# A change to a kernel

A Trainium2 kernel in Tile for eight cores. Each change is traced through the code before it is run; then its result is given, and at the end why.

## The inputs

From the reference program:

~~~python
D_MODEL = 1024
BATCH = 1
SEQ = 256
DEPTH = 2
HEAD_DIM = 64
A_GROUPS = 4
A_CHUNK = 128
A_GROUP_DIM = 128
A_WIDTH = A_GROUPS * A_GROUP_DIM
B_PATTERNS = ((128, 1), (512, 4), (2048, 16))
B_GROUPS = len(B_PATTERNS)
B_HEADS_PER_GROUP = 4
B_WIDTH = B_GROUPS * B_HEADS_PER_GROUP * HEAD_DIM
B_OUT = B_HEADS_PER_GROUP * HEAD_DIM
B_QBLOCK = 128
C_HEADS = 8
C_WIDTH = C_HEADS * HEAD_DIM
C_QBLOCK = 128
N_BRANCH = 3
SPLIT_A = 2 * A_WIDTH
SPLIT_B = SPLIT_A + 3 * B_WIDTH
SPLIT_C = SPLIT_B + 3 * C_WIDTH
IN_COLS = SPLIT_C + N_BRANCH * D_MODEL
D_FF = 2816
EPS = 1e-6
kernel_name = "hybrid_gated_gmlp_dilated_stickbreaking_block"
_first_inputs = setup_float32
_narrow_inputs = setup_float32
~~~

## The kernel

This version passes the check below. Parts that the changes do not touch are left out, as marked.

~~~python
from concourse import mybir, bass
BF = mybir.dt.bfloat16
F32 = mybir.dt.float32
I32 = mybir.dt.int32
ALU = mybir.AluOpType
ACT = mybir.ActivationFunctionType
AX = mybir.AxisListType
EPS = 1e-6
NEG = -1e30
SA, SB, SC = 1024, 3328, 4864
M8 = ("core_a", "core_b", "hbm")
def input_shard_spec():
    spec = {}
    for g in ("ffn1_post_g", "mix_pre_g", "mix_post_g", "ffn2_pre_g", "ffn2_post_g",
              "a_ln_g", "a_ln_b"):
        spec[g] = (None, M8)
    for w in ("ffn1_wo", "ffn2_wo", "w_pa", "w_pb", "w_pc", "w_o"):
        spec[w] = (None, None, M8)
    spec["a_ws"] = (None, ("core_a", "core_b"), None, None)
    spec["a_bs"] = (None, ("core_a", "core_b"), None)
    return spec
def kernel(tc, ins, outs):
    nc = tc.nc
    out = outs[0]
    pid = nc.partition_id()
    with tc.sbuf_pool(name="sb", bufs=1) as pool, tc.sbuf_pool(name="wk", bufs=2) as wk, \
            tc.psum_pool(name="ps", bufs=1) as pp:
        Body(tc, nc, ins, out, pid, pool, wk, pp).run()
class Body:
    def __init__(s, tc, nc, ins, out, pid, pool, wk, pp):
        s.tc, s.nc, s.ins, s.out, s.pid, s.pool, s.wk, s.pp = tc, nc, ins, out, pid, pool, wk, pp
        s.n, s.bi, s.kept, s.live = 0, 5, {}, []
        s.chunks = []
        s.gs2 = s.T([1, 4], F32, 'gs2')
        s.gsb = s.T([1, 8], BF, 'gsb')
    def T(s, shape, dt, name):
        return s.pool.tile(shape, dt, name=name)
    def W(s, shape, dt, tag):
        s.n += 1
        return s.wk.tile(shape, dt, name=f"{tag}_{s.n}", tag=tag, bufs=2 if tag in ("gs", "th", "pp", "aa", "xt", "xg", "xn", "V2", "Rc", "q", "gg") else 1)
    def bank(s, dt=F32, keep=False):
        s.n += 1
        while True:
            s.bi = (s.bi + 1) % 6
            if s.bi not in s.kept.values():
                break
        b = s.pp.tile([128, 512 if dt == F32 else 1024], dt, name=f"bk_{s.n}", tag=f"bk{s.bi}", bufs=1)
        if keep:
            s.kept[id(b)] = s.bi
            s.live.append(b)
        return b
    def free(s, *banks):
        for b in banks:
            del s.kept[id(b)]
    def sc(s, dt=F32):
        s.n += 1
        return s.pp.tile([128, 1024 if dt == F32 else 2048], dt, name=f"sc_{s.n}", tag="sc", bufs=1)
    def load_ffn(s, l, f):
        s.stage = 3 * l + f - (f == 1)
        nc, pid = s.nc, s.pid
        wi, wo = s.ins[f"ffn{f}_wi"], s.ins[f"ffn{f}_wo"]
        g = s.pool.tile([128, 8, 352], BF, name=f"wg{f}{l}", tag="wg", bufs=3)
        u = s.pool.tile([128, 8, 352], BF, name=f"wu{f}{l}", tag="wu", bufs=3)
        o = s.pool.tile([128, 8, 3, 128], BF, name=f"wo{f}{l}", tag="wo", bufs=3)
        def wic(dst, h, off):
            ks = slice(2 * h, 2 * h + 2)
            s.add(0.55, lambda: nc.sync.dma_start(out=dst[:, ks], in_=wi[l, 256 * h:256 * h + 256, bass.ds(pid * 352 + off, 352)].rearrange("(k p) c -> p k c", p=128)))
# ... lines 68 to 71 left out
        def woc(h):
            s.add(0.78, lambda: nc.sync.dma_start(out=o[:, 4 * h:4 * h + 4, 0:2], in_=wv[4 * h:4 * h + 4, 0:256].rearrange("r (p j) c -> p r (j c)", j=2)))
        def woe(h):
            s.add(0.55, lambda: nc.sync.dma_start(out=o[0:96, 4 * h:4 * h + 4, 2], in_=wv[4 * h:4 * h + 4, 256:352].rearrange("r p c -> p r c")))
# ... lines 76 to 81 left out
    def load_mix(s, l):
        s.stage = 3 * l + 1
        nc, pid, ins = s.nc, s.pid, s.ins
        w = s.pool.tile([128, 8, 1280], BF, name=f"win{l}", tag="win", bufs=1)
        src = ins["w_in"]
        def col(dst, base, n):
            s.add(0.73, lambda: nc.sync.dma_start(out=w[:, :, dst:dst + n], in_=src[l, :, bass.ds(base, n)].rearrange("(k p) c -> p k c", p=128)))
        def colh(dst, base, n, h):
            s.add(0.73, lambda: nc.sync.dma_start(out=w[:, 4 * h:4 * h + 4, dst:dst + n], in_=src[l, 512 * h:512 * h + 512, bass.ds(base, n)].rearrange("(k p) c -> p k c", p=128)))
        hd = (pid // 2) * 64
# ... lines 92 to 115 left out
        wo = s.T([128, 8, 128], BF, f"wom{l}")
# ... lines 117 to 119 left out
        return w, wac, wb, wo
    def add(s, cost, fn):
        s.chunks.append((s.stage, cost, fn))
    def need(s, stage):
        while s.chunks and s.chunks[0][0] <= stage + .01:
            s.chunks.pop(0)[2]()
    def pump(s, us, gate=None, hops=1):
        if not s.chunks or us <= 0:
            return
        if gate is not None:
            d = s.gs2[0:1, 0:1] if gate.dtype == F32 else s.gsb[0:1, 0:1]
            s.nc.sync.dma_start(out=d, in_=gate)
            if hops > 1:
                s.nc.sync.dma_start(out=s.gs2[0:1, 2:3] if gate.dtype == F32 else s.gsb[0:1, 4:5], in_=d)
        while s.chunks and us >= s.chunks[0][1] / 2:
            us -= s.chunks[0][1]
            s.chunks.pop(0)[2]()
    GN = ("ffn1_pre_g", "mix_pre_g", "ffn2_pre_g", "ffn1_post_g", "mix_post_g", "ffn2_post_g")
    def setup(s):
        nc, ins = s.nc, s.ins
# ... lines 140 to 142 left out
        for t in range(2):
            nc.sync.dma_start(out=s.xs[:, t], in_=ins["x"][0, 128 * t:128 * t + 128, :])
        nc.scalar.dma_start(out=g8[:], in_=ins["ffn1_pre_g"][0, :].rearrange("(k p) -> k p", k=8))
        s.pump(4.4)
        s.gr = s.T([1, 6, 2, 128], BF, "gr")
        nc.sync.dma_start(out=s.gr[:, 0], in_=ins[s.GN[0]][:, bass.ds(s.pid * 128, 128)].rearrange("(o l) c -> o l c", o=1))
        for i in range(1, 6):
            nc.sync.dma_start(out=s.gr[:, i], in_=ins[s.GN[i]][:, :].rearrange("(o l) c -> o l c", o=1))
        s.gl = s.T([1, 2, 64], BF, "gl")
        nc.sync.dma_start(out=s.gl[:], in_=ins["a_ln_g"][:, :].rearrange("(o l) c -> o l c", o=1))
        s.ws = s.T([128, 2, 128], BF, "ws")
        nc.sync.dma_start(out=s.ws[:], in_=ins["a_ws"][:, 0].rearrange("l t q -> t l q"))
        s.wb2 = s.T([2, 2, 128], BF, "wb2")
        nc.sync.dma_start(out=s.wb2[1:2], in_=ins["a_bs"][:, 0].rearrange("(o l) c -> o l c", o=1))
        s.zb = s.T([128, 512], BF, "zb")
        nc.vector.memset(s.zb[:], 0.0)
        s.lb2 = s.T([2, 2, 64], BF, "lb2")
        nc.vector.memset(s.lb2[:], 1.0)
        nc.sync.dma_start(out=s.lb2[0:1], in_=ins["a_ln_b"][:, :].rearrange("(o l) c -> o l c", o=1))
        s.pump(4.1)
        s.onesf = s.T([128, 128], F32, "onesf")
# ... lines 164 to 170 left out
        s.mh = s.T([128, 2], F32, "mh")
        nc.vector.memset(s.mh[:], -0.5)
        s.idb = s.T([128, 128], BF, "idb")
        nc.vector.tensor_copy(s.idb[:], s.idf[:])
        b = s.bank()
        for _ in range(5):
# ... lines 177 to 192 left out
        s.pre, s.post, s.pn = (s.T([128, 6, 128], F32, n) for n in ("pre", "post", "pn"))
        s.g8 = g8
    def gain_rows(s, g):
# ... lines 196 to 198 left out
        for l in range(2):
# ... lines 200 to 202 left out
            else:
                nc.scalar.copy(dst, b[:, 128 * l:128 * l + 128])
    def setup2a(s):
        nc = s.nc
        s.bm = s.T([128, 3, 256], BF, "bmx")
        vp = nc.vector.partition_id()
        s.x = s.T([128, 2, 128], F32, "x0")
        nc.vector.tensor_copy(s.x[:], s.xs[:, :, bass.ds(vp * 128, 128)])
        s.qb = vp % 2
        s.qoff = s.qb * 128
        for i, g in enumerate((0, 2, 1)):
            nc.vector.tensor_copy(s.bm[:, i], s.bc[:, g, bass.ds(128 - s.qoff, 256)])
        s.wm = s.T([128, 2, 128], BF, "wm")
        for l in range(2):
            nc.gpsimd.affine_select(out=s.wm[:, l], in_=s.ws[:, l], pattern=[[-1, 128]], compare_op=ALU.is_ge, fill=0.0, base=0, channel_multiplier=1)
    def setup2b(s, step):
        nc = s.nc
        if step == 0:
            for g in (3, 1):
                s.gain_rows(g)
            s.wT = s.T([128, 2, 128], BF, "wT")
            b = s.bank(BF)
            for l in range(2):
                nc.tensor.transpose(b[:, 128 * l:128 * l + 128], s.wm[:, l], s.idb[:])
            nc.vector.tensor_copy(s.wT[:], b[:, 0:256])
            for i in (0, 3):
                nc.gpsimd.tensor_tensor(out=s.pn[:, i], in0=s.post[:, i], in1=s.pre[:, i + 1], op=ALU.mult)
        elif step == 1:
            for g in (4, 2):
                s.gain_rows(g)
            b = s.bank()
            nc.tensor.matmul(b[0:1, 0:256], lhsT=s.onesb[:, 0:1], rhs=s.wT[:], start=True, stop=True)
            nc.scalar.copy(s.wb2[0:1], b[0:1, 0:256])
            for i in (1, 4):
                nc.gpsimd.tensor_tensor(out=s.pn[:, i], in0=s.post[:, i], in1=s.pre[:, i + 1], op=ALU.mult)
        else:
            for g in (0, 5):
                s.gain_rows(g)
            s.ga, s.ab = s.T([128, 2, 64], F32, "ga"), s.T([128, 2, 64], F32, "ab")
            b = s.bank()
            nc.tensor.matmul(b[:, 0:128], lhsT=s.onesb[0:1, :], rhs=s.gl[0:1].rearrange("o l c -> o (l c)"), start=True, stop=True)
            nc.scalar.mul(s.ga[:], b[:, 0:128], 0.5)
            b = s.bank()
            for l in range(2):
                nc.tensor.matmul(b[:, 64 * l:64 * l + 64], lhsT=s.wb2[:, l], rhs=s.lb2[:, l], start=True, stop=True)
            nc.scalar.mul(s.ab[:], b[:, 0:128], 0.5)
            nc.gpsimd.tensor_tensor(out=s.pn[:, 2], in0=s.post[:, 2], in1=s.pre[:, 3], op=ALU.mult)
    def warm(s, n, ev):
        nc = s.nc
        b = s.bank()
        for _ in range(n):
            if ev.dtype == F32:
                nc.tensor.matmul(b[0:2, 0:128], lhsT=ev, rhs=s.idf[:], start=True, stop=True)
            else:
                nc.tensor.matmul(b[:, 0:512], lhsT=ev, rhs=s.zb[:], start=True, stop=True)
    def make_exchanges(s):
        names = []
        X, AG, S = [128, 2, 8, 128], [128, 8, 256], [128, 9, 2]
        for i, k in enumerate(("f10", "m0", "f20", "f11", "m1", "f21")):
            if k[0] == "f":
                names += [(f"a{j}{k}", AG, BF, f"act{j}") for j in range(2)]
                names += [(f"a2{t}{k}", X, BF, "act2") for t in range(2)]
            else:
                names += [(f"ln{k}", [128, 8, 4], F32, None), (f"ya{k}", [64, 8, 256], BF, "ya"), (f"yc{k}", AG, BF, "yc"),
                          (f"yb{k}", [64, 8, 128], BF, "yb")]
                names += [(f"mg{t}{k}", X, BF, "mg") for t in range(2)]
            names += [(f"s{k}", S, F32, None)]
            if i < 5:
                names += [(f"t{k}", [128, 8, 4], F32, None), (f"x0{k}", X, BF, f"xg{(i + 1) % 2}"), (f"x1{k}", X, BF, f"xg{(i + 1) % 2}")]
        names += [(f"o{t}", [128, 8, 128], BF, None) for t in range(2)]
        s.ex, bufs = {}, {}
        for i, (n, sh, dt, tag) in enumerate(names):
            tag = n if tag is None else tag
            if tag not in bufs:
                bufs[tag] = s.T(sh, dt, "r_" + tag)
            s.ex[n] = (i, bufs[tag])
        return len(names), [b[:, 0:8] if b.shape[1] == 9 else b[:] for b in bufs.values()]
    def send(s, name, src, dst=None):
        i, buf = s.ex[name]
        o = buf[:] if dst is None else dst(buf)
        inc = s.cc.remote_dma_broadcast_einops(o, src, remote_sem=s.cc.sems[i], repeat="R p f -> S p R f")
        s.cc.wait_inc(s.cc.sems[i], inc, acquire=[o])
        return buf
    def sq_cols(s, src, dst):
        for t in range(2):
            sq = s.W([128, 128], BF, f"sqs{t}")
            s.nc.scalar.activation(sq[:], src[t], ACT.Square, scale=1.0 / 32, accum_out=dst[:, t:t + 1])
        return sq
    def rsum(s, r, tag, n=2):
        o = s.W([128, n], F32, tag)
        s.nc.vector.tensor_reduce(out=o[:], in_=r[:].rearrange("p r f -> p f r"), axis=AX.X, op=ALU.add)
        return o
    def make_R(s):
        s.Rc = s.W([128, 2], F32, "Rc")
        s.nc.gpsimd.tensor_tensor(out=s.Rc[:], in0=s.V2[:], in1=s.mh[:], op=ALU.pow)
    def make_hl(s):
        nc = s.nc
        s.hi, s.lo = s.W([128, 2], BF, "hi"), s.W([128, 2], BF, "lo")
        nc.vector.tensor_copy(s.hi[:], s.Rc[:])
        nc.vector.tensor_tensor(out=s.lo[:], in0=s.Rc[:], in1=s.hi[:], op=ALU.subtract)
    def bcast_R(s, b=None):
        nc = s.nc
        b = s.bank() if b is None else b
        for t in range(2):
            for v, e in ((s.hi, False), (s.lo, True)):
                nc.tensor.matmul(b[:, 128 * t:128 * t + 128], lhsT=v[:, t:t + 1].to_broadcast([128, 128]), rhs=s.idb[:], start=not e, stop=e)
        s.Rb = s.W([128, 256], F32, "Rb")
        nc.scalar.copy(s.Rb[:], b[:, 0:256])
    def xg_send(s, key, xg):
        nc = s.nc
        s.xt = s.W([128, 2, 128], BF, "xt")
        b = [s.bank(), s.bank()]
        for t in range(2):
            nc.tensor.matmul(b[t][:, 0:128], lhsT=xg[t], rhs=s.idb[:], start=True, stop=True)
        nc.vector.tensor_copy(s.xt[:, 0], b[0][:, 0:128])
        X = s.send(f"x0{key}", s.xt[:, 0], lambda b: b[:, 0])
        nc.scalar.copy(s.xt[:, 1], b[1][:, 0:128])
        s.send(f"x1{key}", s.xt[:, 1], lambda b: b[:, 1])
        return X
    def start(s):
        nc = s.nc
        X = s.first[2][:].rearrange("p a b c -> p (a b c)")[:, 0:2048].rearrange("p (t k c) -> p t k c", t=2, k=8)
        sq = s.first[1][:].rearrange("p a b -> p (a b)")
        st = s.T([128, 2], F32, "st0")
# ... lines 327 to 335 left out
        def square(t):
            nc.scalar.activation(sq[:, 1024 * t:1024 * t + 1024], s.xs[:, t], ACT.Square, scale=1.0 / 32, accum_out=st[:, t:t + 1])
# ... lines 338 to 343 left out
        square(1)
        s.free(*bs)
        s.V2 = s.W([128, 2], F32, "V2")
        nc.vector.tensor_scalar(out=s.V2[:], in0=st[:], scalar1=EPS, scalar2=None, op0=ALU.add)
        s.make_R()
        s.make_hl()
        return X
    def residual(s, y, i, key, epsV2, rp):
        nc = s.nc
        last = i == 5
        st = s.T([128, 2], F32, f"st{key}")
        xp = s.W([128, 2, 128], F32, "xp")
        if not last:
            for t in range(2):
                nc.gpsimd.tensor_tensor(out=xp[:, t], in0=s.x[:, t], in1=s.pre[:, i + 1], op=ALU.mult)
        sq = s.sq_cols([b[:, 0:128] for b in y], st)
        r = s.send(f"s{key}", st[:], lambda b: b[:, 0:8])
        rb = s.ex[f"s{key}"][1]
        yg, ygn = (s.W([128, 2, 128], F32, n) for n in ("yg", "ygn"))
        s.warm(7, sq[:])
        s.pump(rp, st[0:1, 1:2])
        if epsV2:
            nc.vector.tensor_scalar(out=rb[:, 8], in0=s.V2[:], scalar1=4 * EPS, scalar2=None, op0=ALU.mult)
        else:
            nc.vector.memset(rb[:, 8], 4 * EPS)
        for t in range(2):
            nc.vector.tensor_tensor(out=yg[:, t], in0=y[t][:, 0:128], in1=s.post[:, i], op=ALU.mult)
        if not last:
            st2 = s.T([128, 4], F32, f"st2{key}")
            for t in range(2):
                sq3 = s.W([128, 128], BF, "sq3")
                nc.scalar.activation(sq3[:], yg[:, t], ACT.Square, scale=1.0 / 32, accum_out=st2[:, 2 + t:3 + t])
            xy = s.W([128, 128], F32, "xy")
            for t in range(2):
                nc.vector.scalar_tensor_tensor(out=xy[:], in0=yg[:, t], scalar=2.0 / 1024, in1=s.x[:, t], op0=ALU.mult, op1=ALU.mult, accum_out=st2[:, t:t + 1])
            r2 = s.send(f"t{key}", st2[:])
            nc.vector.tensor_tensor(out=ygn[:, 0], in0=y[0][:, 0:128], in1=s.pn[:, i], op=ALU.mult)
        v1 = s.rsum(r, "v1")
        if not last:
            nc.vector.tensor_tensor(out=ygn[:, 1], in0=y[1][:, 0:128], in1=s.pn[:, i], op=ALU.mult)
        s.free(*y)
        q = s.W([128, 2], F32, "q")
        for t in range(2):
            nc.gpsimd.tensor_tensor(out=q[:, t:t + 1], in0=v1[:, t:t + 1], in1=s.mh[:, t:t + 1], op=ALU.pow)
        xn = s.W([128, 2, 128], BF if last else F32, "xfin" if last else "xn")
        if last:
            for t in range(2):
                nc.vector.scalar_tensor_tensor(out=xn[:, t], in0=yg[:, t], scalar=q[:, t:t + 1], in1=s.x[:, t], op0=ALU.mult, op1=ALU.add)
                O = s.send(f"o{t}", xn[:, t])
                nc.sync.dma_start(out=s.out[0, 128 * t:128 * t + 128, :].rearrange("p (r d) -> p r d", r=8), in_=O[:])
            return None
        xg = s.W([128, 2, 128], BF, "xg")
        for t in range(2):
            nc.vector.scalar_tensor_tensor(out=xg[:, t], in0=ygn[:, t], scalar=q[:, t:t + 1], in1=xp[:, t], op0=ALU.mult, op1=ALU.add)
        X = s.xg_send(key, [xg[:, t] for t in range(2)])
        s.warm(4, s.xt[:, 1])
        sm = s.rsum(r2, "sm", 4)
        t1, t2, t3 = (s.W([128, 2], F32, n) for n in ("t1", "t2", "t3"))
        nc.vector.tensor_tensor(out=t1[:], in0=sm[:, 2:4], in1=q[:], op=ALU.mult)
        nc.vector.tensor_tensor(out=t2[:], in0=sm[:, 0:2], in1=t1[:], op=ALU.add)
        nc.vector.tensor_tensor(out=t3[:], in0=t2[:], in1=q[:], op=ALU.mult)
        V2 = s.W([128, 2], F32, "V2")
        nc.vector.tensor_tensor(out=V2[:], in0=t3[:], in1=s.V2[:], op=ALU.add)
        s.V2 = V2
        s.make_R()
        for t in range(2):
            nc.vector.scalar_tensor_tensor(out=xn[:, t], in0=yg[:, t], scalar=q[:, t:t + 1], in1=s.x[:, t], op0=ALU.mult, op1=ALU.add)
        s.x = xn
        s.make_hl()
        return X
    def mm8(s, out, lhs, X, t=None):
        for k in range(8):
            rhs = X[:, :, k, :] if t is None else X[:, t, k, :]
            s.nc.tensor.matmul(out, lhsT=lhs(k), rhs=rhs, start=(k == 0), stop=(k == 7))
    def ffn(s, l, f, X, W, pumps, korder=False):
        nc = s.nc
        wg, wu, wo = W
        s.pump(pumps[0], s.V2[0:1, 0:1], 1)
        s.need(3 * l + f - (f == 1))
        key = f"f{f}{l}"
        acts = []
        bgs, bus, gss, ps = [], [], [], []
        def gate(j):
            m = 128 if j < 2 else 96
            gs = s.W([128, 256], F32, "gs")
            nc.vector.tensor_tensor(out=gs[0:m], in0=bgs[j][0:m, 0:256], in1=s.Rb[0:m], op=ALU.mult)
            th = s.W([128, 256], F32, "th")
            nc.scalar.activation(th[0:m], gs[0:m], ACT.Tanh, scale=0.5)
            if j > 0:
                s.pump(pumps[j], th[0:1, 0:1], 1)
            gss.append((gs, th))
        def silu(j):
            m = 128 if j < 2 else 96
            gs, th = gss[j]
            p = s.W([128, 256], F32, "pp")
            nc.vector.scalar_tensor_tensor(out=p[0:m], in0=th[0:m], scalar=1.0, in1=gs[0:m], op0=ALU.add, op1=ALU.mult)
            ps.append(p)
        def out(j):
            a = s.W([128, 256], BF, "aa")
            if j < 2:
                nc.vector.tensor_tensor(out=a[:], in0=ps[j][:], in1=bus[j][:, 0:256], op=ALU.mult)
                acts.append(s.send(f"a{j}{key}", a[:]))
            else:
                for t in range(2):
                    ts = slice(128 * t, 128 * t + 128)
                    nc.vector.tensor_tensor(out=a[0:96, ts], in0=ps[j][0:96, ts], in1=bus[j][0:96, ts], op=ALU.mult)
                    A = s.send(f"a2{t}{key}", a[0:96, ts], lambda b, t=t: b[0:96, t])
                acts.append(A)
                s.pump(pumps[3], a[0:1, 128:129])
            s.free(bgs[j], bus[j])
        M = (128, 128, 96)
        C = (slice(0, 256, 2), slice(1, 256, 2), slice(256, 352))
        for j in range(3):
            bgs.append(s.bank(keep=True))
            bus.append(s.bank(keep=True))
        if korder:
            def part(h, j):
                for b, w in ((bgs[j], wg), (bus[j], wu)):
                    for k in (2 * h, 2 * h + 1):
                        nc.tensor.matmul(b[0:M[j], 0:256], lhsT=w[:, k, C[j]], rhs=X[:, :, k, :], start=(k == 0), stop=(k == 7))
            for h, j in ((0, 0), (0, 1), (1, 0), (1, 1), (0, 2), (1, 2), (2, 0), (2, 1), (2, 2)):
                part(h, j)
            s.bcast_R(s.sc())
            for j in range(3):
                part(3, j)
        else:
            G, U = (lambda k: wg[:, k, C[0]]), (lambda k: wu[:, k, C[0]])
            s.mm8(bgs[0][:, 0:128], G, X, 0)
            s.bcast_R(s.sc())
            s.mm8(bus[0][:, 0:128], U, X, 0)
            s.mm8(bgs[0][:, 128:256], G, X, 1)
            s.mm8(bus[0][:, 128:256], U, X, 1)
            for j in (1, 2):
                s.mm8(bgs[j][0:M[j], 0:256], lambda k: wg[:, k, C[j]], X)
                s.mm8(bus[j][0:M[j], 0:256], lambda k: wu[:, k, C[j]], X)
        for j in range(3):
            gate(j)
            silu(j)
            out(j)
        if l == 0 and f == 1:
            s.setup2a()
            s.setup2b(0)
        s.need(3 * l + f - (f == 1) + .5)
        y = [s.bank(keep=True), s.bank(keep=True)]
        for j in range(3):
            m = M[j]
            for t in range(2):
                for r in range(8):
                    nc.tensor.matmul(y[t][:, 0:128], lhsT=acts[j][0:m, r, 128 * t:128 * t + 128] if j < 2 else acts[j][0:m, t, r, :], rhs=wo[0:m, r, j, :], start=(j == 0 and r == 0), stop=(j == 2 and r == 7))
        return s.residual(y, 3 * l + (0 if f == 1 else 2), key, True, pumps[4])
    def mixer(s, l, X, W, pumps):
        nc = s.nc
        w, wac, wb, wo = W
        key = f"m{l}"
        s.pump(pumps[0], s.V2[0:1, 0:1], 1)
        s.need(3 * l + 1)
        if l == 0:
            s.setup2b(1)
            s.setup2b(2)
        def proj(b, c0, ks=range(8)):
            for k in ks:
                nc.tensor.matmul(b[:, 0:256], lhsT=w[:, k, c0:c0 + 128], rhs=X[:, :, k, :], start=(k == 0), stop=(k == 7))
# ... lines 506 to 508 left out
        t0, t1 = s.W([128, 128], BF, "t0"), s.W([128, 256], BF, "t1")
        t2, t3 = s.W([128, 256], BF, "t2"), s.W([128, 256], BF, "t3")
# ... lines 511 to 513 left out
        bA, b1, b0 = (s.bank(keep=True) for _ in range(3))
        def tok(b, t, n, c0):
            for k in range(8):
                nc.tensor.matmul(b[:, n * t:n * t + n], lhsT=X[:, t, k, :], rhs=w[:, k, c0:c0 + n], start=(k == 0), stop=(k == 7))
        for t in range(2):
            tok(bA, t, 128, 512)
            s.mm8(b1[:, 128 * t:128 * t + 128], lambda k: w[:, k, 128:256], X, t)
            if t == 0:
                s.bcast_R()
            nc.scalar.activation(av[:, t], bA[:, 128 * t:128 * t + 128], ACT.Copy, scale=s.Rc[:, t:t + 1])
            s.mm8(b0[:, 128 * t:128 * t + 128], lambda k: w[:, k, 0:128], X, t)
        b3, b2 = s.bank(keep=True), s.bank(keep=True)
        proj(b3, 384)
        proj(b2, 256)
# ... lines 528 to 576 left out
        th, u = s.W([128, 384], F32, "cth"), s.W([128, 384], F32, "cu")
# ... lines 578 to 586 left out
        sm = s.W([128, 1], F32, "bsum")
# ... lines 588 to 593 left out
        nc.gpsimd.tensor_scalar(out=var2[:], in0=var[:], scalar1=0.0, scalar2=4 * EPS, op0=ALU.max, op1=ALU.add)
        nc.gpsimd.tensor_tensor(out=rl[:], in0=var2[:], in1=s.mh[:], op=ALU.pow)
        nc.vector.tensor_tensor_scan(out=pc[:, 130:386], data0=u[:, 128:384], data1=s.zer[:, 0:256], initial=1.0, op0=ALU.mult, op1=ALU.add)
        nc.vector.tensor_tensor_scan(out=pc[:, 1:129], data0=u[:, 0:128], data1=s.zer[:, 0:128], initial=1.0, op0=ALU.mult, op1=ALU.add)
# ... lines 598 to 637 left out
        YB = s.send(f"yb{key}", pb[:])
# ... lines 639 to 644 left out
        YC = s.send(f"yc{key}", payc[64:128], lambda b: b[64:128])
# ... lines 646 to 654 left out
        YA = s.send(f"ya{key}", paya[:])
# ... lines 656 to 658 left out
        g2 = s.bank(keep=True)
        proj(g2, 1152)
        gt = s.W([128, 3, 256], F32, "gt")
# ... lines 662 to 667 left out
        pC, pB, pA = s.bank(), s.bank(), [s.bank(), s.bank()]
# ... lines 669 to 672 left out
        T = (slice(0, 128), slice(128, 256))
# ... lines 674 to 677 left out
        m1 = s.W([128, 3, 256], F32, "m1")
        for i, (g, b) in ((1, (1, pB)), (0, (2, pC))):
            nc.vector.scalar_tensor_tensor(out=m1[:, i], in0=gt[:, g], scalar=1.0, in1=b[:, 0:256], op0=ALU.add, op1=ALU.mult)
        m2 = s.W([128, 256], F32, "m2")
        nc.vector.tensor_tensor(out=m2[:], in0=m1[:, 0], in1=m1[:, 1], op=ALU.add)
        m3 = s.W([128, 256], BF, "m3")
        for t in range(2):
            ts = T[t]
            nc.vector.scalar_tensor_tensor(out=m1[:, 2, ts], in0=gt[:, 0, ts], scalar=1.0, in1=pA[t][:, 0:128], op0=ALU.add, op1=ALU.mult)
            nc.vector.tensor_tensor(out=m3[:, ts], in0=m2[:, ts], in1=m1[:, 2, ts], op=ALU.add)
            MG = s.send(f"mg{t}{key}", m3[:, ts], lambda b, t=t: b[:, t])
# ... lines 689 to 695 left out
    def run(s):
        n, bufs = s.make_exchanges()
        G = [list(range(8))]
        W = {}
        s.first = [s.pool.tile([128, 8, 352], BF, name=f"first{g}", tag=g, bufs=3) for g in ("wg", "wu")]
        s.first.append(s.pool.tile([128, 8, 3, 128], BF, name="firstwo", tag="wo", bufs=3))
# ... lines 702 to 704 left out
        P = PUMPS
        with s.tc.collective(replica_groups=G, shared_outs=bufs, sems=n) as cc, s.tc.manual_schedule():
            s.cc = cc
            s.setup()
            X = s.start()
            X = s.ffn(0, 1, X, W["f1", 0], P[0], True)
            W["f1", 1] = s.load_ffn(1, 1)
            X = s.mixer(0, X, W["m", 0], P[1])
            W["m", 1] = s.load_mix(1)
            W["f2", 1] = s.load_ffn(1, 2)
            X = s.ffn(0, 2, X, W["f2", 0], P[2])
            X = s.ffn(1, 1, X, W["f1", 1], P[3])
            X = s.mixer(1, X, W["m", 1], P[4])
            s.pump(99)
            X = s.ffn(1, 2, X, W["f2", 1], P[5])
PUMPS = ((0, .7, .7, 2.2, 1.1), (6, 8, 1.1, 1.4, 1.1), (4.4, .6, .6, 1.2, 1.1), (4.4, .6, .6, 1.2, 1.1), (5.5, 4.5, 1.7, 1.4, 1.1), (0, 0, 0, 0, 0))
~~~

## The check

Each version is built for the chip and then run in the instruction-level simulator with its race detector on. The run must end, and the outputs must be finite and agree with the reference within bounds. A version can fail by a data race, a semaphore race, a deadlock, NaN or inf, wrong values, a read of memory that it has not written, or a refusal by the build. The simulator fills memory that was never written with NaN and refuses most reads of bytes that still belong to an earlier tile. Tile gives a tile its slot at its first write; tiles of one tag take their slots in the order in which the code first writes them, while other ready work may be reordered; a deadlock over slots is found when the kernel is built.

## Change 1, to the kernel above

~~~diff
--- before.py
+++ after.py
@@ -37,7 +37,7 @@
         return s.pool.tile(shape, dt, name=name)
     def W(s, shape, dt, tag):
         s.n += 1
-        return s.wk.tile(shape, dt, name=f"{tag}_{s.n}", tag=tag, bufs=2 if tag in ("gs", "th", "pp", "aa", "xt", "xg", "xn", "V2", "Rc", "q", "gg") else 1)
+        return s.wk.tile(shape, dt, name=f"{tag}_{s.n}", tag=tag, bufs=2 if tag in ("gs", "th", "pp", "aa0", "aa1", "aa2", "xt", "xg", "xn", "V20", "V21", "Rc", "q", "gg") else 1)
     def bank(s, dt=F32, keep=False):
         s.n += 1
         while True:
@@ -143,23 +143,23 @@
         for t in range(2):
             nc.sync.dma_start(out=s.xs[:, t], in_=ins["x"][0, 128 * t:128 * t + 128, :])
         nc.scalar.dma_start(out=g8[:], in_=ins["ffn1_pre_g"][0, :].rearrange("(k p) -> k p", k=8))
-        s.pump(4.4)
+        s.pump(7.1)
         s.gr = s.T([1, 6, 2, 128], BF, "gr")
-        nc.sync.dma_start(out=s.gr[:, 0], in_=ins[s.GN[0]][:, bass.ds(s.pid * 128, 128)].rearrange("(o l) c -> o l c", o=1))
-        for i in range(1, 6):
-            nc.sync.dma_start(out=s.gr[:, i], in_=ins[s.GN[i]][:, :].rearrange("(o l) c -> o l c", o=1))
+        for i in (3, 1, 4, 2, 5):
+            nc.scalar.dma_start(out=s.gr[:, i], in_=ins[s.GN[i]][:, :].rearrange("(o l) c -> o l c", o=1))
         s.gl = s.T([1, 2, 64], BF, "gl")
-        nc.sync.dma_start(out=s.gl[:], in_=ins["a_ln_g"][:, :].rearrange("(o l) c -> o l c", o=1))
+        s.wb2 = s.T([2, 2, 128], BF, "wb2")
         s.ws = s.T([128, 2, 128], BF, "ws")
         nc.sync.dma_start(out=s.ws[:], in_=ins["a_ws"][:, 0].rearrange("l t q -> t l q"))
-        s.wb2 = s.T([2, 2, 128], BF, "wb2")
+        nc.sync.dma_start(out=s.gr[:, 0], in_=ins[s.GN[0]][:, bass.ds(s.pid * 128, 128)].rearrange("(o l) c -> o l c", o=1))
         nc.sync.dma_start(out=s.wb2[1:2], in_=ins["a_bs"][:, 0].rearrange("(o l) c -> o l c", o=1))
+        nc.sync.dma_start(out=s.gl[:], in_=ins["a_ln_g"][:, :].rearrange("(o l) c -> o l c", o=1))
         s.zb = s.T([128, 512], BF, "zb")
         nc.vector.memset(s.zb[:], 0.0)
         s.lb2 = s.T([2, 2, 64], BF, "lb2")
         nc.vector.memset(s.lb2[:], 1.0)
         nc.sync.dma_start(out=s.lb2[0:1], in_=ins["a_ln_b"][:, :].rearrange("(o l) c -> o l c", o=1))
-        s.pump(4.1)
+        s.pump(1.5)
         s.onesf = s.T([128, 128], F32, "onesf")
         nc.vector.memset(s.onesf[:], 1.0)
         s.zer = s.T([128, 384], F32, "zer")
@@ -257,18 +257,18 @@
                 nc.tensor.matmul(b[:, 0:512], lhsT=ev, rhs=s.zb[:], start=True, stop=True)
     def make_exchanges(s):
         names = []
-        X, AG, S = [128, 2, 8, 128], [128, 8, 256], [128, 9, 2]
+        X, AG, S = [128, 2, 8, 128], [128, 8, 256], [128, 9, 1]
         for i, k in enumerate(("f10", "m0", "f20", "f11", "m1", "f21")):
             if k[0] == "f":
-                names += [(f"a{j}{k}", AG, BF, f"act{j}") for j in range(2)]
-                names += [(f"a2{t}{k}", X, BF, "act2") for t in range(2)]
+                names += [(f"a{j}{t}{k}", X, BF, f"act{j}") for j in range(3) for t in range(2)]
             else:
                 names += [(f"ln{k}", [128, 8, 4], F32, None), (f"ya{k}", [64, 8, 256], BF, "ya"), (f"yc{k}", AG, BF, "yc"),
                           (f"yb{k}", [64, 8, 128], BF, "yb")]
                 names += [(f"mg{t}{k}", X, BF, "mg") for t in range(2)]
-            names += [(f"s{k}", S, F32, None)]
+            names += [(f"s{t}{k}", S, F32, None) for t in range(2)]
             if i < 5:
-                names += [(f"t{k}", [128, 8, 4], F32, None), (f"x0{k}", X, BF, f"xg{(i + 1) % 2}"), (f"x1{k}", X, BF, f"xg{(i + 1) % 2}")]
+                names += [(f"t{t}{k}", [128, 8, 2], F32, None) for t in range(2)]
+                names += [(f"x{t}{k}", X, BF, f"xg{(i + 1) % 2}") for t in range(2)]
         names += [(f"o{t}", [128, 8, 128], BF, None) for t in range(2)]
         s.ex, bufs = {}, {}
         for i, (n, sh, dt, tag) in enumerate(names):
@@ -283,42 +283,24 @@
         inc = s.cc.remote_dma_broadcast_einops(o, src, remote_sem=s.cc.sems[i], repeat="R p f -> S p R f")
         s.cc.wait_inc(s.cc.sems[i], inc, acquire=[o])
         return buf
-    def sq_cols(s, src, dst):
-        for t in range(2):
-            sq = s.W([128, 128], BF, f"sqs{t}")
-            s.nc.scalar.activation(sq[:], src[t], ACT.Square, scale=1.0 / 32, accum_out=dst[:, t:t + 1])
-        return sq
     def rsum(s, r, tag, n=2):
         o = s.W([128, n], F32, tag)
         s.nc.vector.tensor_reduce(out=o[:], in_=r[:].rearrange("p r f -> p f r"), axis=AX.X, op=ALU.add)
         return o
-    def make_R(s):
-        s.Rc = s.W([128, 2], F32, "Rc")
-        s.nc.gpsimd.tensor_tensor(out=s.Rc[:], in0=s.V2[:], in1=s.mh[:], op=ALU.pow)
-    def make_hl(s):
-        nc = s.nc
-        s.hi, s.lo = s.W([128, 2], BF, "hi"), s.W([128, 2], BF, "lo")
-        nc.vector.tensor_copy(s.hi[:], s.Rc[:])
-        nc.vector.tensor_tensor(out=s.lo[:], in0=s.Rc[:], in1=s.hi[:], op=ALU.subtract)
-    def bcast_R(s, b=None):
-        nc = s.nc
-        b = s.bank() if b is None else b
-        for t in range(2):
-            for v, e in ((s.hi, False), (s.lo, True)):
-                nc.tensor.matmul(b[:, 128 * t:128 * t + 128], lhsT=v[:, t:t + 1].to_broadcast([128, 128]), rhs=s.idb[:], start=not e, stop=e)
+    def make_R(s, t):
+        s.nc.gpsimd.tensor_tensor(out=s.Rc[:, t:t + 1], in0=s.V2[t][:], in1=s.mh[:, t:t + 1], op=ALU.pow)
+    def make_hl(s, t):
+        nc, c = s.nc, slice(t, t + 1)
+        nc.vector.tensor_copy(s.hi[:, c], s.Rc[:, c])
+        nc.vector.tensor_tensor(out=s.lo[:, c], in0=s.Rc[:, c], in1=s.hi[:, c], op=ALU.subtract)
+    def new_R(s):
+        s.Rc, s.hi, s.lo = s.W([128, 2], F32, "Rc"), s.W([128, 2], BF, "hi"), s.W([128, 2], BF, "lo")
         s.Rb = s.W([128, 256], F32, "Rb")
-        nc.scalar.copy(s.Rb[:], b[:, 0:256])
-    def xg_send(s, key, xg):
-        nc = s.nc
-        s.xt = s.W([128, 2, 128], BF, "xt")
-        b = [s.bank(), s.bank()]
-        for t in range(2):
-            nc.tensor.matmul(b[t][:, 0:128], lhsT=xg[t], rhs=s.idb[:], start=True, stop=True)
-        nc.vector.tensor_copy(s.xt[:, 0], b[0][:, 0:128])
-        X = s.send(f"x0{key}", s.xt[:, 0], lambda b: b[:, 0])
-        nc.scalar.copy(s.xt[:, 1], b[1][:, 0:128])
-        s.send(f"x1{key}", s.xt[:, 1], lambda b: b[:, 1])
-        return X
+    def bcast_R(s, t, b):
+        nc, c = s.nc, slice(128 * t, 128 * t + 128)
+        for v, e in ((s.hi, False), (s.lo, True)):
+            nc.tensor.matmul(b[:, c], lhsT=v[:, t:t + 1].to_broadcast([128, 128]), rhs=s.idb[:], start=not e, stop=e)
+        nc.scalar.copy(s.Rb[:, c], b[:, c])
     def start(s):
         nc = s.nc
         X = s.first[2][:].rearrange("p a b c -> p (a b c)")[:, 0:2048].rearrange("p (t k c) -> p t k c", t=2, k=8)
@@ -343,73 +325,104 @@
             nc.scalar.activation(X[:, 1, k], bs[1][:, 128 * k:128 * k + 128], ACT.Copy, scale=g8T[:, k:k + 1])
         square(1)
         s.free(*bs)
-        s.V2 = s.W([128, 2], F32, "V2")
-        nc.vector.tensor_scalar(out=s.V2[:], in0=st[:], scalar1=EPS, scalar2=None, op0=ALU.add)
-        s.make_R()
-        s.make_hl()
+        s.new_R()
+        s.V2 = [s.W([128, 1], F32, f"V2{t}") for t in range(2)]
+        for t in range(2):
+            nc.vector.tensor_scalar(out=s.V2[t][:], in0=st[:, t:t + 1], scalar1=EPS, scalar2=None, op0=ALU.add)
+            s.make_R(t)
+            s.make_hl(t)
         return X
+    def make_xp(s, i):
+        if i < 5:
+            s.xp = s.W([128, 2, 128], F32, "xp")
+            for t in range(2):
+                s.nc.gpsimd.tensor_tensor(out=s.xp[:, t], in0=s.x[:, t], in1=s.pre[:, i + 1], op=ALU.mult)
     def residual(s, y, i, key, epsV2, rp):
         nc = s.nc
         last = i == 5
-        st = s.T([128, 2], F32, f"st{key}")
-        xp = s.W([128, 2, 128], F32, "xp")
-        if not last:
+        st = [s.T([128, 1], F32, f"st{t}{key}") for t in range(2)]
+        st2 = [s.T([128, 2], F32, f"su{t}{key}") for t in range(2)]
+        rs, rt, v1, sq = [None] * 2, [None] * 2, [None] * 2, [None] * 2
+        q = s.W([128, 2], F32, "q")
+        yg = s.W([128, 2, 128], F32, "yg")
+        ygn = None if last else s.W([128, 2, 128], F32, "ygn")
+        xg = None if last else s.W([128, 2, 128], BF, "xg")
+        xn = s.W([128, 2, 128], BF if last else F32, "xfin" if last else "xn")
+        V2 = [s.W([128, 1], F32, f"V2{t}") for t in range(2)]
+        oldV2, oldx = s.V2, s.x
+        for t in range(2):
+            rb = s.ex[f"s{t}{key}"][1]
+            if epsV2:
+                nc.vector.tensor_scalar(out=rb[:, 8], in0=oldV2[t][:], scalar1=4 * EPS, scalar2=None, op0=ALU.mult)
+            else:
+                nc.vector.memset(rb[:, 8], 4 * EPS)
+        def A(t):
+            sq[t] = s.W([128, 128], BF, f"sqs{t}")
+            nc.scalar.activation(sq[t][:], y[t][:, 0:128], ACT.Square, scale=1.0 / 32, accum_out=st[t][:])
+            rs[t] = s.send(f"s{t}{key}", st[t][:], lambda b: b[:, 0:8])
+        def B(t):
+            nc.vector.tensor_tensor(out=yg[:, t], in0=y[t][:, 0:128], in1=s.post[:, i], op=ALU.mult)
+            if last:
+                return
+            sq3 = s.W([128, 128], BF, f"sq3{t}")
+            nc.scalar.activation(sq3[:], yg[:, t], ACT.Square, scale=1.0 / 32, accum_out=st2[t][:, 1:2])
+            nc.vector.tensor_tensor(out=ygn[:, t], in0=y[t][:, 0:128], in1=s.pn[:, i], op=ALU.mult)
+            xy = s.W([128, 128], F32, "xy")
+            nc.vector.scalar_tensor_tensor(out=xy[:], in0=yg[:, t], scalar=2.0 / 1024, in1=oldx[:, t], op0=ALU.mult, op1=ALU.mult, accum_out=st2[t][:, 0:1])
+        def Bs(t):
+            rt[t] = s.send(f"t{t}{key}", st2[t][:])
+        def C(t):
+            v1[t] = s.rsum(rs[t], f"v1{t}", 1)
+            nc.gpsimd.tensor_tensor(out=q[:, t:t + 1], in0=v1[t][:], in1=s.mh[:, t:t + 1], op=ALU.pow)
+        def D(t):
+            nc.vector.scalar_tensor_tensor(out=xg[:, t], in0=ygn[:, t], scalar=q[:, t:t + 1], in1=s.xp[:, t], op0=ALU.mult, op1=ALU.add)
+            b = s.bank()
+            nc.tensor.matmul(b[:, 0:128], lhsT=xg[:, t], rhs=s.idb[:], start=True, stop=True)
+            nc.scalar.copy(s.xt[:, t], b[:, 0:128])
+            return s.send(f"x{t}{key}", s.xt[:, t], lambda b: b[:, t])
+        def E(t):
+            sm = s.rsum(rt[t], f"sm{t}", 2)
+            t2 = s.W([128, 1], F32, f"t2{t}")
+            nc.vector.scalar_tensor_tensor(out=t2[:], in0=sm[:, 1:2], scalar=q[:, t:t + 1], in1=sm[:, 0:1], op0=ALU.mult, op1=ALU.add)
+            nc.vector.scalar_tensor_tensor(out=V2[t][:], in0=t2[:], scalar=q[:, t:t + 1], in1=oldV2[t][:], op0=ALU.mult, op1=ALU.add)
+        def F(t):
+            nc.vector.scalar_tensor_tensor(out=xn[:, t], in0=yg[:, t], scalar=q[:, t:t + 1], in1=oldx[:, t], op0=ALU.mult, op1=ALU.add)
+        A(0)
+        s.pump(rp, st[0][0:1, 0:1])
+        B(0)
+        if last:
+            C(0)
+            A(1)
+            B(1)
             for t in range(2):
-                nc.gpsimd.tensor_tensor(out=xp[:, t], in0=s.x[:, t], in1=s.pre[:, i + 1], op=ALU.mult)
-        sq = s.sq_cols([b[:, 0:128] for b in y], st)
-        r = s.send(f"s{key}", st[:], lambda b: b[:, 0:8])
-        rb = s.ex[f"s{key}"][1]
-        yg, ygn = (s.W([128, 2, 128], F32, n) for n in ("yg", "ygn"))
-        s.warm(7, sq[:])
-        s.pump(rp, st[0:1, 1:2])
-        if epsV2:
-            nc.vector.tensor_scalar(out=rb[:, 8], in0=s.V2[:], scalar1=4 * EPS, scalar2=None, op0=ALU.mult)
-        else:
-            nc.vector.memset(rb[:, 8], 4 * EPS)
-        for t in range(2):
-            nc.vector.tensor_tensor(out=yg[:, t], in0=y[t][:, 0:128], in1=s.post[:, i], op=ALU.mult)
-        if not last:
-            st2 = s.T([128, 4], F32, f"st2{key}")
-            for t in range(2):
-                sq3 = s.W([128, 128], BF, "sq3")
-                nc.scalar.activation(sq3[:], yg[:, t], ACT.Square, scale=1.0 / 32, accum_out=st2[:, 2 + t:3 + t])
-            xy = s.W([128, 128], F32, "xy")
-            for t in range(2):
-                nc.vector.scalar_tensor_tensor(out=xy[:], in0=yg[:, t], scalar=2.0 / 1024, in1=s.x[:, t], op0=ALU.mult, op1=ALU.mult, accum_out=st2[:, t:t + 1])
-            r2 = s.send(f"t{key}", st2[:])
-            nc.vector.tensor_tensor(out=ygn[:, 0], in0=y[0][:, 0:128], in1=s.pn[:, i], op=ALU.mult)
-        v1 = s.rsum(r, "v1")
-        if not last:
-            nc.vector.tensor_tensor(out=ygn[:, 1], in0=y[1][:, 0:128], in1=s.pn[:, i], op=ALU.mult)
-        s.free(*y)
-        q = s.W([128, 2], F32, "q")
-        for t in range(2):
-            nc.gpsimd.tensor_tensor(out=q[:, t:t + 1], in0=v1[:, t:t + 1], in1=s.mh[:, t:t + 1], op=ALU.pow)
-        xn = s.W([128, 2, 128], BF if last else F32, "xfin" if last else "xn")
-        if last:
-            for t in range(2):
-                nc.vector.scalar_tensor_tensor(out=xn[:, t], in0=yg[:, t], scalar=q[:, t:t + 1], in1=s.x[:, t], op0=ALU.mult, op1=ALU.add)
+                if t == 1:
+                    C(1)
+                F(t)
                 O = s.send(f"o{t}", xn[:, t])
                 nc.sync.dma_start(out=s.out[0, 128 * t:128 * t + 128, :].rearrange("p (r d) -> p r d", r=8), in_=O[:])
             return None
-        xg = s.W([128, 2, 128], BF, "xg")
-        for t in range(2):
-            nc.vector.scalar_tensor_tensor(out=xg[:, t], in0=ygn[:, t], scalar=q[:, t:t + 1], in1=xp[:, t], op0=ALU.mult, op1=ALU.add)
-        X = s.xg_send(key, [xg[:, t] for t in range(2)])
-        s.warm(4, s.xt[:, 1])
-        sm = s.rsum(r2, "sm", 4)
-        t1, t2, t3 = (s.W([128, 2], F32, n) for n in ("t1", "t2", "t3"))
-        nc.vector.tensor_tensor(out=t1[:], in0=sm[:, 2:4], in1=q[:], op=ALU.mult)
-        nc.vector.tensor_tensor(out=t2[:], in0=sm[:, 0:2], in1=t1[:], op=ALU.add)
-        nc.vector.tensor_tensor(out=t3[:], in0=t2[:], in1=q[:], op=ALU.mult)
-        V2 = s.W([128, 2], F32, "V2")
-        nc.vector.tensor_tensor(out=V2[:], in0=t3[:], in1=s.V2[:], op=ALU.add)
-        s.V2 = V2
-        s.make_R()
-        for t in range(2):
-            nc.vector.scalar_tensor_tensor(out=xn[:, t], in0=yg[:, t], scalar=q[:, t:t + 1], in1=s.x[:, t], op0=ALU.mult, op1=ALU.add)
-        s.x = xn
-        s.make_hl()
+        s.xt = s.W([128, 2, 128], BF, "xt")
+        s.V2, s.x = V2, xn
+        Bs(0)
+        C(0)
+        A(1)
+        s.warm(3, sq[0][:])
+        X = D(0)
+        E(0)
+        B(1)
+        s.free(*y)
+        C(1)
+        Bs(1)
+        s.new_R()
+        s.make_R(0)
+        s.warm(3, sq[1][:])
+        D(1)
+        s.make_hl(0)
+        F(0)
+        E(1)
+        s.make_R(1)
+        F(1)
+        s.make_hl(1)
         return X
     def mm8(s, out, lhs, X, t=None):
         for k in range(8):
@@ -418,87 +431,102 @@
     def ffn(s, l, f, X, W, pumps, korder=False):
         nc = s.nc
         wg, wu, wo = W
-        s.pump(pumps[0], s.V2[0:1, 0:1], 1)
+        i = 3 * l + (0 if f == 1 else 2)
+        s.pump(pumps[0], s.V2[0][0:1, 0:1])
         s.need(3 * l + f - (f == 1))
         key = f"f{f}{l}"
-        acts = []
-        bgs, bus, gss, ps = [], [], [], []
-        def gate(j):
-            m = 128 if j < 2 else 96
-            gs = s.W([128, 256], F32, "gs")
-            nc.vector.tensor_tensor(out=gs[0:m], in0=bgs[j][0:m, 0:256], in1=s.Rb[0:m], op=ALU.mult)
-            th = s.W([128, 256], F32, "th")
-            nc.scalar.activation(th[0:m], gs[0:m], ACT.Tanh, scale=0.5)
-            if j > 0:
-                s.pump(pumps[j], th[0:1, 0:1], 1)
-            gss.append((gs, th))
-        def silu(j):
-            m = 128 if j < 2 else 96
-            gs, th = gss[j]
-            p = s.W([128, 256], F32, "pp")
-            nc.vector.scalar_tensor_tensor(out=p[0:m], in0=th[0:m], scalar=1.0, in1=gs[0:m], op0=ALU.add, op1=ALU.mult)
-            ps.append(p)
-        def out(j):
-            a = s.W([128, 256], BF, "aa")
-            if j < 2:
-                nc.vector.tensor_tensor(out=a[:], in0=ps[j][:], in1=bus[j][:, 0:256], op=ALU.mult)
-                acts.append(s.send(f"a{j}{key}", a[:]))
-            else:
-                for t in range(2):
-                    ts = slice(128 * t, 128 * t + 128)
-                    nc.vector.tensor_tensor(out=a[0:96, ts], in0=ps[j][0:96, ts], in1=bus[j][0:96, ts], op=ALU.mult)
-                    A = s.send(f"a2{t}{key}", a[0:96, ts], lambda b, t=t: b[0:96, t])
-                acts.append(A)
-                s.pump(pumps[3], a[0:1, 128:129])
-            s.free(bgs[j], bus[j])
+        acts = [None] * 3
         M = (128, 128, 96)
         C = (slice(0, 256, 2), slice(1, 256, 2), slice(256, 352))
-        for j in range(3):
-            bgs.append(s.bank(keep=True))
-            bus.append(s.bank(keep=True))
+        def tanh(gs, m, n, tag):
+            th = s.W([128, n], F32, tag)
+            nc.scalar.activation(th[0:m], gs, ACT.Tanh, scale=0.5)
+            return th
+        def silu2(th, gs, m, n, tag):
+            p = s.W([128, n], F32, tag)
+            nc.vector.scalar_tensor_tensor(out=p[0:m], in0=th[0:m], scalar=1.0, in1=gs, op0=ALU.add, op1=ALU.mult)
+            return p
+        def out(j, t, p, u):
+            m = M[j]
+            a = s.W([128, 128], BF, f"aa{j}")
+            nc.vector.tensor_tensor(out=a[0:m], in0=p, in1=u, op=ALU.mult)
+            acts[j] = s.send(f"a{j}{t}{key}", a[0:m], lambda b: b[0:m, t])
+            return a
         if korder:
+            bgs, bus = [], []
+            for j in range(3):
+                bgs.append(s.bank(keep=True))
+                bus.append(s.bank(keep=True))
             def part(h, j):
                 for b, w in ((bgs[j], wg), (bus[j], wu)):
                     for k in (2 * h, 2 * h + 1):
                         nc.tensor.matmul(b[0:M[j], 0:256], lhsT=w[:, k, C[j]], rhs=X[:, :, k, :], start=(k == 0), stop=(k == 7))
             for h, j in ((0, 0), (0, 1), (1, 0), (1, 1), (0, 2), (1, 2), (2, 0), (2, 1), (2, 2)):
                 part(h, j)
-            s.bcast_R(s.sc())
+            b = s.sc()
+            for t in range(2):
+                s.bcast_R(t, b)
             for j in range(3):
                 part(3, j)
+            for j in range(3):
+                m = M[j]
+                gs = s.W([128, 256], F32, "gs")
+                nc.vector.tensor_tensor(out=gs[0:m], in0=bgs[j][0:m, 0:256], in1=s.Rb[0:m], op=ALU.mult)
+                p = silu2(tanh(gs[0:m], m, 256, "th"), gs[0:m], m, 256, "pp")
+                for t in range(2):
+                    c = slice(128 * t, 128 * t + 128)
+                    a = out(j, t, p[0:m, c], bus[j][0:m, c])
+                if j > 0:
+                    s.pump(pumps[j], a[0:1, 0:1])
+                s.free(bgs[j], bus[j])
+            s.setup2a()
+            s.make_xp(i)
         else:
-            G, U = (lambda k: wg[:, k, C[0]]), (lambda k: wu[:, k, C[0]])
-            s.mm8(bgs[0][:, 0:128], G, X, 0)
-            s.bcast_R(s.sc())
-            s.mm8(bus[0][:, 0:128], U, X, 0)
-            s.mm8(bgs[0][:, 128:256], G, X, 1)
-            s.mm8(bus[0][:, 128:256], U, X, 1)
-            for j in (1, 2):
-                s.mm8(bgs[j][0:M[j], 0:256], lambda k: wg[:, k, C[j]], X)
-                s.mm8(bus[j][0:M[j], 0:256], lambda k: wu[:, k, C[j]], X)
-        for j in range(3):
-            gate(j)
-            silu(j)
-            out(j)
-        if l == 0 and f == 1:
-            s.setup2a()
+            for t in range(2):
+                P = [s.bank(keep=True) for _ in range(3)]
+                def grp(b, c0, w, j):
+                    for k in range(8):
+                        nc.tensor.matmul(b[0:M[j], c0:c0 + 128], lhsT=w[:, k, C[j]], rhs=X[:, t, k, :], start=(k == 0), stop=(k == 7))
+                grp(P[0], 0, wg, 0)
+                grp(P[0], 128, wg, 1)
+                s.bcast_R(t, s.sc())
+                grp(P[1], 0, wu, 0)
+                grp(P[1], 128, wg, 2)
+                grp(P[2], 0, wu, 1)
+                grp(P[2], 128, wu, 2)
+                Rt = s.Rb[:, 128 * t:128 * t + 128]
+                gs = s.W([128, 256], F32, "gs")
+                nc.vector.tensor_tensor(out=gs[:].rearrange("p (j c) -> p j c", j=2), in0=P[0][:, 0:256].rearrange("p (j c) -> p j c", j=2), in1=Rt.unsqueeze(1).to_broadcast([128, 2, 128]), op=ALU.mult)
+                p = silu2(tanh(gs[:], 128, 256, "th"), gs[:], 128, 256, "pp")
+                g2 = s.W([128, 128], F32, "gs2")
+                nc.vector.tensor_tensor(out=g2[0:96], in0=P[1][0:96, 128:256], in1=Rt[0:96], op=ALU.mult)
+                th2 = tanh(g2[0:96], 96, 128, "th2")
+                out(0, t, p[:, 0:128], P[1][:, 0:128])
+                out(1, t, p[:, 128:256], P[2][:, 0:128])
+                p2 = silu2(th2, g2[0:96], 96, 128, "pp2")
+                a = out(2, t, p2[0:96], P[2][0:96, 128:256])
+                s.free(*P)
+                s.pump(pumps[1 + t], a[0:1, 0:1])
+                if t == 0:
+                    s.make_xp(i)
+        if korder:
             s.setup2b(0)
         s.need(3 * l + f - (f == 1) + .5)
         y = [s.bank(keep=True), s.bank(keep=True)]
-        for j in range(3):
-            m = M[j]
-            for t in range(2):
+        for t in range(2):
+            for j in range(3):
                 for r in range(8):
-                    nc.tensor.matmul(y[t][:, 0:128], lhsT=acts[j][0:m, r, 128 * t:128 * t + 128] if j < 2 else acts[j][0:m, t, r, :], rhs=wo[0:m, r, j, :], start=(j == 0 and r == 0), stop=(j == 2 and r == 7))
-        return s.residual(y, 3 * l + (0 if f == 1 else 2), key, True, pumps[4])
+                    nc.tensor.matmul(y[t][:, 0:128], lhsT=acts[j][0:M[j], t, r, :], rhs=wo[0:M[j], r, j, :], start=(j == 0 and r == 0), stop=(j == 2 and r == 7))
+            if korder and t == 0:
+                s.setup2b(1)
+        return s.residual(y, i, key, True, pumps[3])
     def mixer(s, l, X, W, pumps):
         nc = s.nc
         w, wac, wb, wo = W
         key = f"m{l}"
-        s.pump(pumps[0], s.V2[0:1, 0:1], 1)
+        s.pump(pumps[0], s.V2[0][0:1, 0:1])
         s.need(3 * l + 1)
         if l == 0:
-            s.setup2b(1)
             s.setup2b(2)
         def proj(b, c0, ks=range(8)):
             for k in ks:
@@ -515,16 +543,16 @@
         def tok(b, t, n, c0):
             for k in range(8):
                 nc.tensor.matmul(b[:, n * t:n * t + n], lhsT=X[:, t, k, :], rhs=w[:, k, c0:c0 + n], start=(k == 0), stop=(k == 7))
+        b3, b2 = s.bank(keep=True), s.bank(keep=True)
         for t in range(2):
             tok(bA, t, 128, 512)
-            s.mm8(b1[:, 128 * t:128 * t + 128], lambda k: w[:, k, 128:256], X, t)
+            for b, c0 in ((b1, 128), (b0, 0), (b3, 384), (b2, 256)):
+                s.mm8(b[:, 128 * t:128 * t + 128], lambda k: w[:, k, c0:c0 + 128], X, t)
             if t == 0:
-                s.bcast_R()
+                b = s.bank()
+                for v in range(2):
+                    s.bcast_R(v, b)
             nc.scalar.activation(av[:, t], bA[:, 128 * t:128 * t + 128], ACT.Copy, scale=s.Rc[:, t:t + 1])
-            s.mm8(b0[:, 128 * t:128 * t + 128], lambda k: w[:, k, 0:128], X, t)
-        b3, b2 = s.bank(keep=True), s.bank(keep=True)
-        proj(b3, 384)
-        proj(b2, 256)
         x2 = s.W([128, 2, 128], F32, "vx2")
         nc.scalar.activation(x2[:], av[:], ACT.Square)
         nc.vector.tensor_tensor(out=t1[:], in0=b1[:, 0:256], in1=s.Rb[:], op=ALU.mult)
@@ -593,6 +621,7 @@
         nc.gpsimd.tensor_tensor(out=var[:], in0=mm[:, 2:4], in1=msq[:], op=ALU.subtract)
         nc.gpsimd.tensor_scalar(out=var2[:], in0=var[:], scalar1=0.0, scalar2=4 * EPS, op0=ALU.max, op1=ALU.add)
         nc.gpsimd.tensor_tensor(out=rl[:], in0=var2[:], in1=s.mh[:], op=ALU.pow)
+        s.make_xp(3 * l + 1)
         nc.vector.tensor_tensor_scan(out=pc[:, 130:386], data0=u[:, 128:384], data1=s.zer[:, 0:256], initial=1.0, op0=ALU.mult, op1=ALU.add)
         nc.vector.tensor_tensor_scan(out=pc[:, 1:129], data0=u[:, 0:128], data1=s.zer[:, 0:128], initial=1.0, op0=ALU.mult, op1=ALU.add)
         ri = s.W([128, 1], F32, "ri")
@@ -676,14 +705,14 @@
                 nc.tensor.matmul(pA[t][:, 0:128], lhsT=wac[0:64, r, :], rhs=YA[:, r, T[t]], start=(r == 0), stop=(r == 7))
         s.warm(4, s.zb[:, 0:128])
         m1 = s.W([128, 3, 256], F32, "m1")
-        for i, (g, b) in ((1, (1, pB)), (0, (2, pC))):
-            nc.vector.scalar_tensor_tensor(out=m1[:, i], in0=gt[:, g], scalar=1.0, in1=b[:, 0:256], op0=ALU.add, op1=ALU.mult)
+        nc.vector.scalar_tensor_tensor(out=m1[:, 1], in0=gt[:, 1], scalar=1.0, in1=pB[:, 0:256], op0=ALU.add, op1=ALU.mult)
         m2 = s.W([128, 256], F32, "m2")
-        nc.vector.tensor_tensor(out=m2[:], in0=m1[:, 0], in1=m1[:, 1], op=ALU.add)
         m3 = s.W([128, 256], BF, "m3")
         for t in range(2):
             ts = T[t]
+            nc.vector.scalar_tensor_tensor(out=m1[:, 0, ts], in0=gt[:, 2, ts], scalar=1.0, in1=pC[:, ts], op0=ALU.add, op1=ALU.mult)
             nc.vector.scalar_tensor_tensor(out=m1[:, 2, ts], in0=gt[:, 0, ts], scalar=1.0, in1=pA[t][:, 0:128], op0=ALU.add, op1=ALU.mult)
+            nc.vector.tensor_tensor(out=m2[:, ts], in0=m1[:, 0, ts], in1=m1[:, 1, ts], op=ALU.add)
             nc.vector.tensor_tensor(out=m3[:, ts], in0=m2[:, ts], in1=m1[:, 2, ts], op=ALU.add)
             MG = s.send(f"mg{t}{key}", m3[:, ts], lambda b, t=t: b[:, t])
         s.pump(pumps[3], m3[0:1, 128:129])
@@ -717,4 +746,4 @@
             X = s.mixer(1, X, W["m", 1], P[4])
             s.pump(99)
             X = s.ffn(1, 2, X, W["f2", 1], P[5])
-PUMPS = ((0, .7, .7, 2.2, 1.1), (6, 8, 1.1, 1.4, 1.1), (4.4, .6, .6, 1.2, 1.1), (4.4, .6, .6, 1.2, 1.1), (5.5, 4.5, 1.7, 1.4, 1.1), (0, 0, 0, 0, 0))
+PUMPS = ((0, .7, .7, 1.1), (6, 6, 1.7, 1.4, 1.1), (3.3, .6, 1.1, 1.1), (2.9, .7, 1.4, 1.1), (5.5, 4.5, 1.7, 1.1, .5), (0, 0, 0, 0))
~~~

### Trace

**Step 1. The diff in order.**
- `W`: tags `aa0..2`, `V20`, `V21` get two slots. The old `aa` and `V2` leave the list.
- `setup`: the pumps become 7.1 and 1.5. Gain rows 1 to 5 move to the scalar queue. The loads of `gl`, `ws`, `wb2` change order.
- `make_exchanges`: per-half `a{j}{t}`, `s{t}`, `t{t}`. `S` becomes [128, 9, 1].
- `sq_cols` and `xg_send` go. `make_R`, `make_hl`, `bcast_R` work per half. `new_R` makes Rc, hi, lo, Rb.
- `start`: V2 is a list of two [128, 1] tiles.
- `make_xp` is new: it reads `s.x` and `s.pre[:, i + 1]` and writes tag `xp`.
- `residual`: split into A to F per half.
- `ffn`: non-korder works by halves with three kept banks. `make_xp(i)` is called inside, and `setup2b(0)` and `setup2b(1)` are placed around the output matmuls.
- `mixer`: `setup2b(1)` is removed, b3 and b2 are kept earlier, `make_xp` is placed before the scans, and m1/m2 go by halves.
- `PUMPS`: new tuples.

**Step 2. Exchange shapes.** Is every rank's payload column consistent? `st[t]` is [128, 1], sent into `b[:, 0:8]` of a [128, 9, 1] buffer. Slot 8 is written by `out=rb[:, 8], in0=oldV2[t][:]`, [128, 1] to [128, 1]. `rsum(rs[t], ..., 1)` reduces nine entries. `make_exchanges` shares `b[:, 0:8] if b.shape[1] == 9`, which still matches. The `t{t}` buffers are [128, 8, 2] and `st2[t]` is [128, 2]: column 0 from xy, column 1 from the square. E uses `sm[:, 1:2]` times q plus `sm[:, 0:1]`, then times q plus V2, the same polynomial as before. These agree.

**Step 3. Activations.** `acts[j]` uses an X-shaped buffer [128, 2, 8, 128]. The send fills `b[0:m, t]`, and the output matmul reads `acts[j][0:M[j], t, r, :]` with m = 128, 128, 96. For j = 2 only 96 partitions are written and only 96 read. Each name has its own semaphore index from `enumerate(names)`, so halves do not share a count.

**Step 4. PSUM banks.** In non-korder, t = 0 keeps three of six banks and frees them after `out(2, ...)`; t = 1 takes three more, and y then keeps two. P[0] holds two groups, columns 0:128 then 128:256. The first group has finished all eight matmuls before the second `start=(k == 0)`, so clearing the bank's written bits (the Trainium skill, PSUM page) cannot break an open sum. In the mixer bA, b1, b0, b3, b2 are five kept, and `b = s.bank()` takes the sixth. The search loop ends provided the left-out lines 506 to 508 and 511 to 513 keep none, and those lines are not guessed at.

**Step 5. Slots with one buffer.** Can `hi`, `lo` or `Rb` cycle? `new_R` only names the tiles. `make_hl(0)` first writes hi after `D(1)`, and the last readers of the old hi are the `bcast_R` matmuls much earlier in the block. The new Rb is first written at the next block's `bcast_R`, after the last use of the old one. `xp` is first written inside a block, after the previous residual's D read the old one. V20 and V21 have two slots: E reads old and writes new. No cycle appears there.

**Step 6. Pump indices.** Non-korder ffn uses `pumps[0]`, `pumps[1 + t]`, `pumps[3]`; korder uses `pumps[1]`, `pumps[2]`, `pumps[3]`. Every ffn tuple has four entries. The mixer's P[1] and P[4] have five.

**Step 7. Who writes `s.pre` before `make_xp` reads it?** This read moved. Previously `xp` was computed inside `residual`, and in the first ffn `s.setup2a()` and `s.setup2b(0)` both came before `return s.residual(...)`. The new korder branch reads:

`s.setup2a()`
`s.make_xp(i)`

and only after the branch:

`if korder:` / `s.setup2b(0)`

With l = 0 and f = 1, i = 0, so `make_xp(0)` executes `in0=s.x[:, t], in1=s.pre[:, i + 1]`, that is `s.pre[:, 1]`, for t = 0 and 1.

`s.x` is written in `setup2a` by `nc.vector.tensor_copy(s.x[:], ...)`, so that operand is good.

For `s.pre[:, 1]`: the tile is made near the end of `setup` by `s.pre, s.post, s.pn = (s.T([128, 6, 128], F32, n) ...)`, followed only by `s.g8 = g8`. The left-out lines of `setup` precede its creation and so cannot fill it under that name. `setup2a`, printed in full, writes bm, x and wm and does not write pre.

The gain rows are produced by `gain_rows(g)`, called in `setup2b`: step 0 for `(3, 1)`, step 1 for `(4, 2)`, step 2 for `(0, 5)`. GN[1] is `mix_pre_g`, which by the index `3 * l + g` supplies pre rows 1 and 4. This is confirmed by step 0 itself, which then forms `s.pn[:, 0]` and `s.pn[:, 3]` from `post[:, i]` and `pre[:, i + 1]`. So row 1 first appears in `setup2b(0)`, after `make_xp(0)` in the code.

**Step 8. Could another place fill it sooner?** `start` has left-out lines 327 to 335 and 338 to 343. What is printed there handles `X`, squares and `g8T`, and nothing printed calls `gain_rows` there. `run` lines 702 to 704 come before `s.setup()`, when `s.pre` does not exist. The ffn is printed whole along the new path, and no call to `gain_rows` lies between `setup2a` and `make_xp`.

**Step 9. Could scheduling rescue it?** Dependencies follow the order in which the code issues accesses. A read issued before the write becomes write-after-read, so the `gain_rows` write must come after the Pool read. `s.pre` also has no write at all before this, so under the first-write rule it has no slot when read. Either way the bytes are not valid. This is certain on every schedule.

**Step 10. Later `make_xp` calls.** m0: i = 1 reads pre row 2, from `setup2b(1)` after y[0]'s matmuls in the first ffn, earlier in code. f20: i = 2 reads row 3, from gain 0 in `setup2b(2)` at mixer start. f11 reads row 4 and m1 reads row 5, both filled. i = 5 is skipped by `if i < 5`. Only the first call is wrong.

**Step 11. Remaining moves.** `setup2b(1)` between the y halves needs `wT` from step 0 and one free bank beside two kept; both hold. m2's halves read m1 columns 0, 1 and ts after they are written.

**Step 12. Weighing.** One fault stands: in the first ffn, `make_xp(0)` reads `s.pre[:, 1]` before `gain_rows(1)` writes it, with no write to `s.pre` anywhere earlier on the printed path. It is deterministic. It should show as a read of never-written memory. NaN on the way, or a scheduling refusal over a tile without a slot, are less likely namings of the same fault. The forecast is a failure by unwritten read.

Verdict before the run: it reads memory that it has not written, or goes out of bounds (chance of passing: 4 in 100).

### Result

The version read memory that it had not written, or went out of bounds.

~~~text
concourse.bass_interp.WorkerFailure: Worker process crashed during simulation: 1 (exit code 1), 2 (exit code 1), 3 (exit code 1), 7 (exit code 1), 8 (exit code 1)
Worker 1 raised RuntimeError: Attempt to read data for sbuf tensor pre_250 (id: 75) accessed memory that's uninitialized
(The other workers' errors are in this exception's `raised`, and on stderr.)
~~~

## Trying a fix

Step 7 found it. The "sbuf tensor pre_250" of the message, reported by worker 1, is the tile `s.pre`, whose row 1 `make_xp(0)` reads before `setup2b(0)` calls `gain_rows(1)`. The call can follow `setup2b(0)` and still precede `residual`; by step 10 the later calls stand.

~~~diff
--- before.py
+++ after.py
@@ -481,5 +481,4 @@
                 s.free(bgs[j], bus[j])
             s.setup2a()
-            s.make_xp(i)
         else:
             for t in range(2):
@@ -512,4 +511,5 @@
         if korder:
             s.setup2b(0)
+            s.make_xp(i)
         s.need(3 * l + f - (f == 1) + .5)
         y = [s.bank(keep=True), s.bank(keep=True)]
~~~

`make_xp(0)` now follows both the copy into `s.x` and the gain rows 3 and 1, and still comes before the output matmuls and D, which reads `s.xp`. The Pool products gain true dependencies; no tile, bank or count is added. The risk is a second fault that the early crash hid, in the half-wise exchanges or in the mixer, where the left-out lines may meet the moved banks. The printed paths show none. Chance of passing: 81 in 100.

The patched version passed the check.

The run confirms that the patched version passes the check with two hunks that move a single call; it was not run on a chip. The patch cures the fault and keeps the whole change: `xp` is still formed before the output matmuls. It gives up only the earlier place of these two Pool products, which now also stand behind the products for `s.pn[:, 0]` and `s.pn[:, 3]`. The printed code shows no other place to mend.

## Why change 1 failed

The deciding rule comes from the check: a Pool product that reads a tile, as here, needs an earlier write, to that tile, of the bytes it reads. Tile orders conflicting accesses as the code issues them, so a write that stands later cannot rescue the read. Before the change, `xp` was formed inside `residual`, called after both setup calls, and that protected the read.

By the code, a chip (not run) would be harmed: the values in row 1 would not be the gains, and D adds `s.xp` into `xg`, whose transposed copy in `s.xt` is sent to all cores.

The trace in hindsight. Step 7 decided it, and it holds. Its row mapping, "the index `3 * l + g`", was inferred past left-out lines of `gain_rows`, with the `s.pn[:, 0]` and `s.pn[:, 3]` products as support. Step 8 also had to argue around unseen lines of `start`; the message and the passing move of the call support its conclusion. Step 9's "it has no slot when read" left a build refusal open; the result settles that, since a program was built and the simulator refused the read. Step 4's bank count and step 11's bank need also lean on left-out lines; the patched version settles both for the simulator. Step 10's rows 2 to 5 recount correctly. Step 6's list for korder is incomplete: `s.pump(pumps[0], s.V2[0][0:1, 0:1])` stands before the branch, so that path reads `pumps[0]` too; its tuple of four entries covers this.

To carry over. When a computation is hoisted out of a later function into an earlier spot, check for every operand, row by row, that the write whose value it needs is issued before the new spot, including rows that staged setup calls fill.
